# A change to a kernel

A Trainium2 kernel in raw Bass for eight cores. Each change is traced through the code before it is run; then its result is given, and at the end why.

## The inputs

From the reference program:

~~~python
D_MODEL = 1024
BATCH = 8
SEQ = 4096
DEPTH = 1
DEC_BATCH = 128
DEC_SEQ = 8
PAST_LEN = 16384
PAGE_SIZE = 128
MIX_WIDTH = D_MODEL
HG_WIDTH = MIX_WIDTH // 2
HG_EXPAND = 128
HG_HEADS = HG_WIDTH // HG_EXPAND
HG_DK = HG_EXPAND
HG_DV = HG_WIDTH // HG_HEADS
HG_CHUNK = 32
SWA_WIDTH = MIX_WIDTH - HG_WIDTH
SWA_HEAD_DIM = 64
SWA_Q_HEADS = SWA_WIDTH // SWA_HEAD_DIM
SWA_KV_HEADS = 2
SWA_GROUP = SWA_Q_HEADS // SWA_KV_HEADS
WINDOW = 128
SWA_SCALE = SWA_HEAD_DIM ** -0.5
D_FF = 4 * D_MODEL
EPS = 1e-6
IN_SPLITS = (HG_WIDTH, HG_WIDTH, HG_WIDTH, HG_WIDTH,
             SWA_Q_HEADS * SWA_HEAD_DIM, SWA_KV_HEADS * SWA_HEAD_DIM, SWA_KV_HEADS * SWA_HEAD_DIM)
N_IN = sum(IN_SPLITS)
kernel_name = 'hymba_hgrn2_swa_sink_decoder_step'
def setup_inputs(seed: int = 0) -> dict:
    key = jax.random.key(seed)
    ks = jax.random.split(key, 16)
    WB = min(WINDOW, PAST_LEN)
    nrm = jax.random.normal
    f32 = jnp.float32
    return {
        'x_prompt': nrm(ks[0], (BATCH, SEQ, D_MODEL), f32),
        'x_sample': nrm(ks[1], (DEC_BATCH, DEC_SEQ, D_MODEL), f32),
        'state_hgrn': 0.5 * nrm(ks[2], (DEPTH, DEC_BATCH, HG_HEADS, HG_DK, HG_DV), f32),
        'cache_swa_k': nrm(ks[3], (DEPTH, DEC_BATCH, WB, SWA_KV_HEADS, SWA_HEAD_DIM), f32),
        'cache_swa_v': nrm(ks[4], (DEPTH, DEC_BATCH, WB, SWA_KV_HEADS, SWA_HEAD_DIM), f32),
        'ln_mix': 1.0 + 0.02 * nrm(ks[5], (DEPTH, D_MODEL), f32),
        'w_in': nrm(ks[6], (DEPTH, D_MODEL, N_IN), f32) * D_MODEL ** -0.5,
        'lb_logits': 0.1 * nrm(ks[7], (DEPTH + 1, HG_HEADS * HG_DK), f32),
        'hg_norm': 1.0 + 0.02 * nrm(ks[8], (DEPTH, HG_DV), f32),
        'sinks': nrm(ks[9], (DEPTH, SWA_Q_HEADS), f32),
        'w_out': nrm(ks[10], (DEPTH, MIX_WIDTH, D_MODEL), f32) * MIX_WIDTH ** -0.5,
        'ln_mlp': 1.0 + 0.02 * nrm(ks[11], (DEPTH, D_MODEL), f32),
        'w_up': nrm(ks[12], (DEPTH, D_MODEL, D_FF), f32) * D_MODEL ** -0.5,
        'w_down': nrm(ks[13], (DEPTH, D_FF, D_MODEL), f32) * D_FF ** -0.5,
        'ln_final': 1.0 + 0.02 * nrm(ks[14], (D_MODEL,), f32),
    }
~~~

## The kernel

This version passes the check below. Parts that the changes do not touch are left out, as marked.

~~~python
import numpy as np
import concourse.bass as bass
import concourse.mybir as mybir
from concourse.bass_utils import run_bass_kernel_spmd
F32 = mybir.dt.float32
BF16 = mybir.dt.bfloat16
U32 = mybir.dt.uint32
AF = mybir.ActivationFunctionType
ALU = mybir.AluOpType
AXX = mybir.AxisListType.X
NCORES = 8
D = 1024
NT = 32
G = 4
NG = NT // G
SMP = NG
NCH = 24
EPS = 1e-6
NST = 6
NXB = 4
NS0 = 6
NEG = -1.0e30
ZQ, ZG, ZF, ZS, ZV, ZK, WO, WU, WD = 0, 1, 2, 3, 4, 5, 6, 8, 16
FRONT_SLOTS = (0, 1)
MLP_SLOTS = (2, 3, 4, 5)
FIRST_SLOT = {ZF: 5, ZQ: 0, ZG: 1, ZS: 2, ZK: 3, ZV: 4, WO: 6, WO + 1: 7}
LATE_STORE = (WU + 2, WU + 3, WD + 1, WD + 4, WU + 5, WU + 7, WD + 3, WD + 6)
BY_COLUMN = (ZQ, ZG, ZF, ZS) + tuple(range(WU, WD))
class Signal:
    def __init__(self, nc, name, known):
        self.sem = nc.alloc_semaphore(name)
        self.known = known.setdefault(name, {})
        self.n = 0
    def tick(self, key, by=1):
        self.n += by
        self.known[key] = self.n
        return self.sem, by
    def __call__(self, key):
        return self.sem, self.known.get(key, 1)
class Eng:
    def __init__(self, h):
        self.h = h
        self.seen = {}
    def wait_ge(self, sem, v):
        if self.seen.get(sem.name, 0) < v:
            self.h.wait_ge(sem, v)
            self.seen[sem.name] = v
class NS:
    pass
def merge(dense, others):
    out, t, i = [], 0.0, 0
    others = sorted(others, key=lambda o: o[1])
    for s, w in dense:
        while i < len(others) and others[i][1] <= t:
            out.append(others[i][0])
            i += 1
        out.append(s)
        t += w
    return out + [s for s, _ in others[i:]]
def spread(steps, a, b):
    n = max(1, len(steps) - 1)
    return [(s, a + (b - a) * i / n) for i, s in enumerate(steps)]
def attention_steps(g):
    out = []
    for j in range(G + 2):
        p, pp = j - 1, j - 2
        now, before = j < G, 0 <= p < G
        if now:
            out += [("h1", g, j), ("s1", g, j, 0)]
        if before:
            out.append(("s3", g, p, 1))
        if now:
            out.append(("e1", g, j, 0))
        if 0 <= pp < G:
            out.append(("n2T", g, pp))
        if now:
            out += [("s2", g, j, 0), ("s1", g, j, 1)]
        if before:
            out.append(("s4", g, p))
        if now:
            out += [("h2", g, j), ("e1", g, j, 1), ("s3", g, j, 0)]
        if before:
            out += [("out", g, p, 0), ("out", g, p, 1)]
        if now:
            out.append(("h3", g, j))
        if before:
            out.append(("n2", g, p))
        if now:
            out += [("s2", g, j, 1), ("h3b", g, j)]
    return out
def inproj_steps(g):
    nt = 1 if g == SMP else G
    w = 0.45 if g == SMP else 1.73
    a = [((k, g, h), w) for k in ("f", "q", "gg") for h in range(4)]
    b = [(("sq", g, h), w) for h in range(4)] + [(("k", g), w)]
    b += [(("vs", g, j), 0.45) for j in range(nt)] + [(("v", g, j), 1.73) for j in range(nt)]
    return a, b
def gate_steps(g):
    out = []
    for h in range(4):
        out += [("ga", g, h), ("gb", g, h)]
    return out
def mlp_steps(g):
    out = []
    for half in range(2):
        for c in range(4):
            out += [(("up", g, half * 16 + c * 4 + i), 1.73) for i in range(4)]
            if g == NG - 1:
                out += [(("up", SMP, half * 16 + d * 4 + i), 0.45) for d in ([], [0], [1], [2, 3])[c] for i in range(4)]
        for nh in range(2):
            tiles = [(g, j) for j in range(G)] + ([(SMP, 0)] if g == NG - 1 else [])
            out += [(("dn", q, half, nh, j), 3.46) for q, j in tiles]
    return out
def with_fins(steps):
    out, due = [], []
    for s in steps:
# ... lines 117 to 128 left out
    return out
def sample_steps():
    g = SMP
    soft = [("ss1", g, 0), ("se1", g, 0), ("ss2", g, 0), ("ss1", g, 1), ("ssr", g, 0), ("se1", g, 1), ("ss3", g, 0),
            ("ss2", g, 1), ("ssr", g, 1), ("ss3", g, 1)]
    out = [("sct", g, 0), ("sct", g, 1), ("h1", g, 0), ("h2", g, 0)]
    seqs = []
    for q in range(16):
        seqs += [("sqa", g, q), ("sqb", g, q)]
    k = 0
    for s in seqs:
        out.append(s)
        if s[0] == "sqb" and s[2] % 3 and k < len(soft):
            out.append(soft[k])
            k += 1
    return out + soft[k:]
def whole_order():
    order = []
    a, b = inproj_steps(0)
    for j in range(G):
        order.append(("n1", 0, j))
        if j:
            order.append(("n1T", 0, j - 1))
    order.append(("n1T", 0, G - 1))
    order += [s for s, _ in a]
    order += merge(b, spread(gate_steps(0), 2.0, 15.0) + spread([("n1", 1, j) for j in range(G)], 3.0, 12.0))
    a, b = inproj_steps(1)
    norms = [(("n1T", 1, j), 0.6) for j in range(G)]
    first = merge(norms + b + a, spread(attention_steps(0), 0.3, 34.0) + spread(gate_steps(1), 30.0, 38.0))
    order += first
    for g in range(NG):
        other = []
        for j in range(G):
            if g > 0 and g + 2 < NG:
                other.append((("xs", g + 2, j), 5.3))
            if g + 2 < NG:
                other.append((("n1", g + 2, j), 18.0 + 9 * j))
                other.append((("xr", g + 1, j), 20.0 + 9 * j))
                other.append((("n1T", g + 2, j), 22.0 + 9 * j))
            elif g == NG - 2:
                other.append((("xr", g + 1, j), 2.0))
        if g + 2 < NG:
            a, b = inproj_steps(g + 2)
            other += spread(attention_steps(g + 1), 3.0 if g else 9.0, 80.0)
            other += spread([s for s, _ in a], 84.0, 96.0) + spread([s for s, _ in b], 96.5, 108.0)
            other += spread(gate_steps(g + 2), 97.0, 109.0)
        elif g == NG - 2:
            a, b = inproj_steps(SMP)
            other += [(("n1", SMP, 0), 20.0), (("n1T", SMP, 0), 26.0)]
            other += spread(attention_steps(g + 1), 0.5, 56.0)
            other += spread([s for s, _ in a], 58.0, 70.0) + spread([s for s, _ in b], 71.0, 77.0)
            other += spread(gate_steps(SMP), 71.0, 77.0) + spread(sample_steps(), 78.0, 109.5)
        else:
            other += [(("h3s", SMP, 0), 0.5), (("h3", SMP, 0), 2.0), (("h3b", SMP, 0), 4.0), (("out", SMP, 0, 0), 6.0),
                      (("out", SMP, 0, 1), 6.0), (("n2", SMP, 0), 8.0), (("n2T", SMP, 0), 11.5)]
        order += merge(mlp_steps(g), other)
    return with_fins(order)
DENSE = ("f", "q", "gg", "sq", "v", "k", "vs", "out", "up", "dn")
ACT_EVICTS = ("f", "q", "gg", "sq", "v", "k", "up")
INPROJ = ("f", "q", "gg", "sq", "v", "k", "vs")
def chunks_of(s):
    k = s[0]
    if k == "dn":
        return [WD + s[3] * 4 + s[2] * 2, WD + s[3] * 4 + s[2] * 2 + 1]
    return [{"f": ZF, "q": ZQ, "gg": ZG, "sq": ZS, "v": ZV, "k": ZK, "vs": ZK, "out": WO, "up": WU}[k]
            + (s[3] if k == "out" else s[2] // 4 if k == "up" else 0)]
def use_of(s, cid):
    g = s[1]
    if s[0] in INPROJ and g == 1:
        g = 0
    if s[0] in ("up", "dn") and g == SMP:
        g = NG - 1
    return g, cid
def build_program(known):
    nc = bass.Bass("TRN2", target_bir_lowering=False, dynamic_dma_scratch_size=4096)
    order = whole_order()
    def sig(name):
        return Signal(nc, name, known)
    dense = [s for s in order if s[0] in DENSE]
    dpos = {s: i for i, s in enumerate(dense)}
    inproj_last = {s[1]: s for s in dense if s[0] in INPROJ}
    norms = [s for s in order if s[0] in ("n1", "fina")]
# ... lines 211 to 215 left out
    at = {s: i for i, s in enumerate(order)}
    assert len(at) == len(order)
    uses, first_of, last_of = [], {}, {}
    for s in dense:
        for c in chunks_of(s):
            u = use_of(s, c)
            if u not in first_of:
                first_of[u] = s
                uses.append(u)
            last_of[u] = s
    slot_of, before, held = {}, {}, {}
    nf = nm = 0
    for u in uses:
        if u[1] < 8 and u[0] == 0:
            sl = FIRST_SLOT[u[1]]
        elif u[1] < 8:
            sl, nf = FRONT_SLOTS[nf % 2], nf + 1
        else:
            sl, nm = MLP_SLOTS[nm % 4], nm + 1
        slot_of[u], before[u] = sl, held.get(sl)
        held[sl] = u
    nth = {}
    stored, cast = {}, set()
    for u in uses:
        i = nth[u[1]] = nth.get(u[1], -1) + 1
# ... lines 241 to 255 left out
    def xslot(g, j):
        return 8 if g == SMP else (g % 2) * 4 + j
    def sslot(g, j):
        return 8 if g == SMP else ((g + 1) % 2) * 4 + j
    def width(g):
        return 128 if g == SMP else 512
    def tiles_of(g):
        return 1 if g == SMP else G
    def din(name, shape):
        return nc.dram_tensor(name, list(shape), F32, kind="ExternalInput").ap()
    def dout(name, shape):
        return nc.dram_tensor(name, list(shape), F32, kind="ExternalOutput").ap()
# ... lines 268 to 287 left out
    wbf_d = nc.dram_tensor("wbf", [NCH, 128, 4096], BF16).ap()
    def sb(name, shape, dt):
        return nc.alloc_sbuf_tensor("s_" + name, [128] + list(shape), dt)[:]
# ... lines 291 to 304 left out
    sink8 = sb("sink8", [10], F32)
    dl, lb, oml, homl, nhoml, bfm, lnho = (sb(n, [4], F32) for n in ("dl", "lb", "oml", "homl", "nhoml", "bfm", "lnho"))
    XR = nc.alloc_sbuf_tensor("XR", [128, 9 * 2048], BF16)
# ... lines 308 to 312 left out
    xnT_t = nc.alloc_sbuf_tensor("xnT", [128, 4096], BF16)
    hnT = [sb("hnT%d" % i, [8, 512], BF16) for i in range(2)]
# ... lines 315 to 317 left out
    vS = [sb("vS%d" % i, [130], BF16) for i in range(9)]
# ... lines 319 to 321 left out
    aT_t = nc.alloc_sbuf_tensor("aT", [128, 20 * 512], BF16)
    wring = [nc.alloc_sbuf_tensor("wr%d" % i, [128, 4096], BF16)[:] for i in range(6)]
# ... lines 324 to 327 left out
    sg_t = nc.alloc_sbuf_tensor("sg4", [128, 2048], F32)
# ... lines 329 to 336 left out
    P = sb("P", [4, 130], BF16)
    PTp, PTc, O_n = (sb(n, [512], BF16) for n in ("PTp", "PTc", "O_n"))
    U = nc.alloc_sbuf_tensor("U", [128, 20 * 512], BF16)
    def view(t, off, shape):
        ap = t[:, off:off + int(np.prod(shape))]
        if len(shape) == 2:
            ap = ap.rearrange("p (a b) -> p a b", a=shape[0])
        return ap
    def group_buffers(t, TB):
        B = NS()
        B.qtT, B.ktT, B.sgT, B.qsT = (view(t, i * 4 * TB, [4, TB]) for i in range(4))
        B.v_tok = view(t, 16 * TB, [TB // 128, 512])
        return B
# ... lines 350 to 358 left out
    def buf(g):
        return Bs if g == SMP else B0 if g == 0 else B1
    def sg4(g, h):
        TB = width(g)
        return sg_t[:, h * TB:(h + 1) * TB]
    def xnT(g):
        return view(xnT_t, 0, [8, width(g)])
    def hT(g):
        return hnTs if g == SMP else hnT[g % 2]
    def aT(g):
        return view(aT_t, 8192, [16, 128]) if g == SMP else view(aT_t, 0, [16, 512])
    def om_of(g, j):
        return omT[0] if g == SMP else omT[j % 2]
    def pb(i, n=512):
        return nc.alloc_psum_tensor("pb%d" % i, [128, n], F32)[:]
    bank = [pb(i) for i in range(4)]
    OB = bank[3]
    SC = pb(4, 1024)
    Sv = SC.rearrange("p (a b) -> p a b", a=4)
# ... lines 378 to 391 left out
        elif k in ("s2", "ss2"):
            shorts.append(("PT",) + r)
        elif k in ("s3", "ss3"):
# ... lines 395 to 400 left out
    def sbank(u):
        return short[spos[u] % 2]
    def dbank(s):
        return bank[dpos[s] % 3]
    pe_dense, act_dense, dve_dense = sig("pe_dense"), sig("act_dense"), sig("dve_dense")
    pe_short, act_short, dve_short = sig("pe_short"), sig("act_short"), sig("dve_short")
# ... lines 407 to 419 left out
    pool_const, dve_const, act_const, ones_ok = sig("pool_const"), sig("dve_const"), sig("act_const"), sig("ones_ok")
# ... lines 421 to 432 left out
    def dense_evicted(s):
        return act_dense(s) if s[0] in ACT_EVICTS else dve_dense(s)
    def short_evicted(u):
        if u[0] == "P" and u[1] != SMP:
            return st_ok(u[1:])
        return act_short(u) if u[0] in ("T", "M", "OT", "sct") or u[:2] == ("PT", SMP) else dve_short(u)
    def tile_before(g, j):
        return (g, j - 1) if j else (g - 1, G - 1) if g else None
    def halves(g, j):
        return [(g, j, 0), (g, j, 1)]
    softs = [s[1:] for s in order if s[0] in ("s1", "ss1")]
    softpos = {s: i for i, s in enumerate(softs)}
    def soft_before(u):
        i = softpos[u]
        return softs[i - 1] if i else None
    hs4 = [slice(h * 128, (h + 1) * 128) for h in range(4)]
    def bc(ap, n):
        return ap.unsqueeze(2).to_broadcast([128, ap.shape[1], n])
    def bm(ap, a):
        return ap.unsqueeze(1).to_broadcast([128, a, ap.shape[1]])
    def v4(ap):
        return ap.rearrange("p (a b) -> p a b", a=4)
    def owner_before(g):
        return None if g < 2 else g - 1
    def free_group(e, g):
        p = owner_before(g)
        if p is not None:
            e.wait_ge(*pe_S((p, G - 1, 1)))
            e.wait_ge(*pe_O((p, G - 1)))
            e.wait_ge(*pe_short(("P", p, G - 1)))
            e.wait_ge(*om_hg((p, G - 1)))
    def free_om(e, g, j):
        n = g * G + j
        if g == SMP:
            e.wait_ge(*pe_dense(("out", NG - 1, G - 1, 1)))
        elif n >= 2:
            e.wait_ge(*pe_dense(("out", (n - 2) // G, (n - 2) % G, 1)))
    def pe_program():
        e = Eng(nc.tensor)
        mm, tr = nc.tensor.matmul, nc.tensor.transpose
        e.wait_ge(*pool_const("ident"))
        def take_dense(s):
            if dpos[s] >= 3:
                e.wait_ge(*dense_evicted(dense[dpos[s] - 3]))
            return dbank(s)
        def weights(s, cid, part=None):
            u = use_of(s, cid)
            sl = slot_of[u]
            if u in cast:
                e.wait_ge(*c_in[sl][0](u))
                if part != 0:
                    e.wait_ge(*c_in[sl][1](u))
            else:
                e.wait_ge(*w_in[sl](u))
            W = wring[sl]
            if cid == ZK:
                return W[:, 0:2048].rearrange("p (k c) -> p k c", k=8)
            if cid in BY_COLUMN:
                return W.rearrange("p (h k c) -> p h k c", h=4, k=8)
            return W.rearrange("p (k c) -> p k c", k=8)
        def take_short(u):
            if spos[u] >= 2:
                e.wait_ge(*short_evicted(shorts[spos[u] - 2]))
            return sbank(u)
        def by_feature(s, src, h):
            TB = width(s[1])
            bk = take_dense(s)
            W = weights(s, chunks_of(s)[0], h // 2)
            for k in range(8):
                ins = mm(bk[:, 0:TB], lhsT=W[:, h, k, :], rhs=src[:, k, :], start=k == 0, stop=k == 7)
            ins.then_inc(*pe_dense.tick(s))
        def by_token(s, j, W, cols):
            bk = take_dense(s)
            src = xnT(s[1])
            for k in range(8):
                ins = mm(bk[:, 0:cols.stop - cols.start], lhsT=src[:, k, j * 128:(j + 1) * 128], rhs=W[:, k, cols],
                         start=k == 0, stop=k == 7)
            ins.then_inc(*pe_dense.tick(s))
        for s in order:
            k, g = s[0], s[1]
            B, TB = buf(g), width(g)
# ... lines 514 to 519 left out
                    ins = tr(bkb[:, c * 128:(c + 1) * 128], xb[:, c * 128:(c + 1) * 128], ident)
                ins.then_inc(*pe_short.tick(s))
            elif k in ("f", "q", "gg", "sq"):
                e.wait_ge(*dve_short(("n1T", g, tiles_of(g) - 1)))
                by_feature(s, xnT(g), s[2])
            elif k == "k":
                bk = take_dense(s)
                W = weights(s, ZK)
                src = xnT(g)
                for c in range(8):
                    ins = mm(bk[:, 0:TB], lhsT=W[:, c, 0:128], rhs=src[:, c, :], start=c == 0, stop=c == 7)
                ins.then_inc(*pe_dense.tick(s))
            elif k == "v":
                by_token(s, s[2], weights(s, ZV), slice(0, 512))
# ... lines 534 to 536 left out
            elif k == "s1":
# ... lines 538 to 541 left out
                if not (g or j):
                    e.wait_ge(*dve_const(("neg", hf)))
                e.wait_ge(*act_dense(("k", g)))
                e.wait_ge(*act_dense(("sq", g, 3)))
                kT = kTr[g % 2]
                k0 = j * 128 if g or j else (j + 1) * 128
# ... lines 548 to 554 left out
            elif k in ("s2", "ss2"):
                u = ("PT",) + s[1:]
                bkb = take_short(u).bitcast(BF16)
                e.wait_ge(*(p_ok(s[1:]) if k == "s2" else pn_ok(s[1:])))
                for i in range(4):
                    ins = tr(bkb[:, hs4[i]], P[:, i, 0:128], ident)
# ... lines 561 to 631 left out
            elif k == "out":
                j = s[2]
                bk = take_dense(s)
                W = weights(s, chunks_of(s)[0])
# ... lines 636 to 642 left out
                e.wait_ge(*dve_short(("n2T", g, tiles_of(g) - 1)))
                by_feature(s, hT(g), s[2] % 4)
            elif k == "dn":
                half, nh, j = s[2], s[3], s[4]
                bk = take_dense(s)
                for r, cid in enumerate(chunks_of(s)):
                    W = weights(s, cid)
# ... lines 650 to 713 left out
        def square(src, sums, s):
            if squares:
                e.wait_ge(*squares[-1])
            tick = ssq2_ok if s[0] == "n2" else ssq_ok
            act(out=junk, in_=src, func=AF.Square, accum_out=sums).then_inc(*tick.tick(s))
            squares.append(tick(s))
        def norm_stats(s, src, ready):
            i = npos[s]
            ssq, tv, rs = stat[i % NST]
            e.wait_ge(*ready)
            if i >= NST:
                p = norms[i - NST]
                e.wait_ge(*(fin_ok(p) if p[0] == "fina" else dve_normed(p)))
            square(src, ssq[:, 0:1], s)
            e.wait_ge(*ssq_ok(s))
            act(out=tv, in_=ssq, func=AF.Ln, scale=1.0 / D, bias=epsc[:, 0:1]).then_inc(*tv_ok.tick(s))
            e.wait_ge(*tv_ok(s))
            act(out=rs, in_=tv, func=AF.Exp, scale=-0.5).then_inc(*rs_ok.tick(s))
# ... lines 732 to 878 left out
    def dve_program():
# ... lines 880 to 882 left out
        def first_constants():
            e.wait_ge(*small_in("all"))
            tt(out=dl, in0=lbl[:, 0:4], in1=lbl[:, 4:8], op=ALU.subtract).then_inc(*dve_const.tick("dl"))
            v.tensor_scalar(out=sink8, in0=sink, scalar1=8.0, scalar2=None, op0=ALU.mult).then_inc(*dve_const.tick("sink8"))
            for i in range(9):
                v.memset(vS[i], 1.0).then_inc(*dve_const.tick(("vS", i)))
            v.memset(Sv[:, :, 0:128], NEG).then_inc(*dve_const.tick(("neg", 0)))
        def gate_constants():
            e.wait_ge(*act_const("lb"))
            v.tensor_scalar(out=oml, in0=lb, scalar1=1.0, scalar2=None, op0=ALU.add).then_inc(*dve_const.tick("e1"))
            e.wait_ge(*dve_const("e1"))
            v.reciprocal(out=lb, in_=oml).then_inc(*dve_const.tick("lb"))
            e.wait_ge(*dve_const("lb"))
            v.tensor_scalar(out=oml, in0=lb, scalar1=-0.5, scalar2=0.5, op0=ALU.mult, op1=ALU.add).then_inc(*dve_const.tick("ho"))
            e.wait_ge(*dve_const("ho"))
            v.tensor_scalar(out=homl, in0=oml, scalar1=1.0e-30, scalar2=None, op0=ALU.max).then_inc(*dve_const.tick("homl"))
            v.tensor_scalar(out=nhoml, in0=oml, scalar1=-1.0, scalar2=None, op0=ALU.mult).then_inc(*dve_const.tick("nhoml"))
            tt(out=bfm, in0=lb, in1=oml, op=ALU.add).then_inc(*dve_const.tick("all"))
        def scaled_rows(s):
            i = xpos[s]
            xs = xres[sslot(s[1], s[2])]
            e.wait_ge(*lnmix_in("in"))
            e.wait_ge(*rs_ok(s))
            if i >= NXB:
                p = xnbs[i - NXB]
                e.wait_ge(*pe_short((p[0] + "T",) + p[1:]))
            stt(out=xnb[i % NXB], in0=xs, scalar=stat[npos[s] % NST][2][:, 0:1], in1=lnmix, op0=ALU.mult,
                op1=ALU.mult).then_inc(*dve_normed.tick(s))
        def softmax_front(u, view4, sk):
            p = soft_before(u)
            e.wait_ge(*cp_ok(u))
            v.tensor_reduce(out=mx, in_=view4, axis=AXX, op=ALU.max).then_inc(*mx_ok.tick(u))
            e.wait_ge(*mx_ok(u))
            tt(out=mxs, in0=mx, in1=sk, op=ALU.max).then_inc(*mxs_ok.tick(u))
            e.wait_ge(*mxs_ok(u))
            if p is not None:
                e.wait_ge(*p_ok(p))
            tt(out=diff[:, :, 128:129], in0=sk.unsqueeze(2), in1=mxs.unsqueeze(2), op=ALU.subtract)
            tt(out=diff[:, :, 0:128], in0=view4, in1=bc(mxs, 128), op=ALU.subtract).then_inc(*diff_ok.tick(u))
        def sequence_keys(q):
            e.wait_ge(*act_short(("T", SMP, 0)))
            if q >= 2:
                e.wait_ge(*pe_short(("P", SMP, q - 2)))
            else:
                e.wait_ge(*om_hg((NG - 1, G - 1)))
            v.tensor_scalar(out=Bs.ktm[q % 2], in0=kt_tok, scalar1=seqmask[:, q:q + 1], scalar2=None,
                            op0=ALU.mult).then_inc(*ktm_ok.tick(q))
        for s in order:
            k, g = s[0], s[1]
            B, TB, nt = buf(g), width(g), tiles_of(g)
            if s == ("f", 0, 0):
                first_constants()
            elif s == ("f", 0, 2):
                gate_constants()
            elif s == ("up", 0, 12):
                e.wait_ge(*pool_const("mnt"))
                v.tensor_reduce(out=mnew, in_=mnt.rearrange("p (s j) -> p j s", j=8), axis=AXX,
                                op=ALU.max).then_inc(*dve_const.tick("mnew"))
            if k == "n1":
                scaled_rows(s)
# ... lines 943 to 951 left out
            elif k in ("n1T", "n2T"):
                j = s[2]
                e.wait_ge(*pe_short(s))
                if k == "n1T":
                    dst = xnT(g)
                    if g:
                        e.wait_ge(*pe_dense(inproj_last[g - 1]))
                else:
                    dst = hT(g)
                    if 2 <= g < SMP:
                        e.wait_ge(*pe_dense(("up", g - 2, 31)))
                v.tensor_copy(out=dst[:, 0:8, j * 128:(j + 1) * 128],
                              in_=sbank(s).bitcast(BF16).rearrange("p (a b) -> p a b", a=8)).then_inc(*dve_short.tick(s))
                if k == "n2T":
                    c = 8 if g == SMP else xslot(g, j)
                    e.wait_ge(*ssq2_ok(("n2", g, j)))
                    if 2 <= g < SMP:
                        e.wait_ge(*dve_dense(("dn", g - 2, 1, 1, j)))
# ... lines 970 to 986 left out
                e.wait_ge(*eb_ok((g, h)))
                e.wait_ge(*act_dense(("q", g, h)))
                tt(out=B.qtT[:, h, :], in0=B.qtT[:, h, :], in1=Eb[:, 0:TB], op=ALU.mult).then_inc(*qt_ok.tick((g, h)))
            elif k == "vs":
                j = s[2]
                dst = vS[8] if g == SMP else vS[(g * G + j) % 8]
                if 2 <= g < SMP:
                    e.wait_ge(*pe_short(("PV", g - 1, 3, 1)))
                if g == SMP or (g == NG - 1 and j == G - 1):
                    e.wait_ge(*kv_ok(g))
                    src = kvout[:, 128:256]
                else:
                    e.wait_ge(*pe_dense(s))
                    src = dbank(s)[:, 0:128]
                v.tensor_copy(out=dst.rearrange("p (a b) -> p a b", a=2)[:, :, 0:64],
                              in_=src.rearrange("p (a b) -> p a b", a=2)).then_inc(*dve_dense.tick(s))
            elif k == "s1":
                u = s[1:]
                e.wait_ge(*pe_S(u))
                e.wait_ge(*pool_const("all"))
                if u[:2] == (0, 0):
                    e.wait_ge(*dve_const(("neg", s[3])))
                v.copy_predicated(out=Sv[:, :, 0:128], mask=bm(mcur.bitcast(U32), 4),
                                  data=Sv[:, :, 128:256]).then_inc(*cp_ok.tick(u))
                softmax_front(u, Sv[:, :, 0:128], sink8[:, 4 * s[3]:4 * s[3] + 4])
                if u == (0, 0, 0):
                    e.wait_ge(*diff_ok(u))
                    v.memset(Sv[:, :, 0:128], NEG).then_inc(*dve_const.tick(("neg", 1)))
            elif k == "s2":
                u = s[1:]
                p = soft_before(u)
# ... lines 1018 to 1027 left out
                tt(out=v4(PTp), in0=pt, in1=bm(maskp, 4), op=ALU.mult)
                tt(out=v4(PTc), in0=pt, in1=bm(maskc, 4), op=ALU.mult).then_inc(*dve_short.tick(("PT",) + u))
            elif k == "s3":
                u = s[1:]
# ... lines 1032 to 1036 left out
                if p is not None:
                    e.wait_ge(*dve_short(("PV",) + p))
                tt(out=den, in0=pv[:, :, 64], in1=es[hf], op=ALU.add).then_inc(*den_ok.tick(u))
                e.wait_ge(*den_ok(u))
# ... lines 1041 to 1096 left out
            elif k == "up":
# ... lines 1098 to 1105 left out
                elif g != SMP:
                    e.wait_ge(*pe_dense(("dn", g - 1, 1, 1, G - 1)))
                r = rl[uppos[s] % 2]
                tt(out=aT(g)[:, fl % 16, :], in0=r[:, 0:TB], in1=r[:, 0:TB], op=ALU.mult).then_inc(*sq_ok.tick((g, fl)))
            elif k == "dn":
# ... lines 1111 to 1113 left out
                if half:
                    e.wait_ge(*dve_dense(("dn", g, 0, nh, j)))
                e.wait_ge(*pe_dense(s))
                c = slice(nh * 512, (nh + 1) * 512)
                stt(out=xres[i][:, c], in0=dbank(s), scalar=rs2[:, i:i + 1], in1=xres[i][:, c], op0=ALU.mult,
# ... lines 1119 to 1128 left out
            elif k == "sqb":
# ... lines 1130 to 1133 left out
                e.wait_ge(*s0b_ok(q))
                tt(out=S0[q % NS0], in0=sbank(u), in1=S0[q % NS0], op=ALU.add).then_inc(*dve_short.tick(u))
            elif k == "ss1":
                u = s[1:]
                e.wait_ge(*pe_S(u))
                e.wait_ge(*dve_const("mnew"))
                sv = v4(SC[:, 0:512])
                v.copy_predicated(out=sv[:, :, 0:8], mask=bm(mnew.bitcast(U32), 4),
                                  data=SC[:, 512:544].rearrange("p (a b) -> p a b", a=4)).then_inc(*cp_ok.tick(u))
                softmax_front(u, sv, sink8[:, 8 + s[2]:9 + s[2]].to_broadcast([128, 4]))
            elif k == "se1":
                u = s[1:]
                e.wait_ge(*p_ok(u))
                v.tensor_reduce(out=den, in_=P[:, :, 0:129], axis=AXX, op=ALU.add).then_inc(*den_ok.tick(u))
                e.wait_ge(*den_ok(u))
                v.reciprocal(out=rden, in_=den).then_inc(*rden_ok.tick(u))
# ... lines 1150 to 1160 left out
            elif k == "ssr":
# ... lines 1162 to 1165 left out
                tt(out=PTn.rearrange("p (s g i) -> p s g i", s=16, g=4),
                   in0=sbank(("R",) + u).rearrange("p (s g i) -> p s g i", s=16, g=4),
                   in1=swm.unsqueeze(2).to_broadcast([128, 16, 4, 8]), op=ALU.mult).then_inc(*dve_short.tick(("R",) + u))
            elif k == "ss3":
                kv = s[2]
# ... lines 1171 to 1174 left out
                v.tensor_copy(out=om_of(g, 0)[rows, 4:8, :].rearrange("p g (s i) -> p s g i", i=8),
                              in_=sbank(u)[rows, :].rearrange("p (s g i) -> p s g i", s=16, g=4)).then_inc(*dve_short.tick(u))
    def pool_program():
        e = Eng(nc.gpsimd)
        p = nc.gpsimd
        GE, SEL = ALU.is_ge, p.affine_select
        def build(ap, name, *cuts, value=1.0):
            p.memset(ap, value).then_inc(*pool_const.tick((name, 0)))
            for i, (pat, base, cm, op, fill) in enumerate(cuts):
                e.wait_ge(*pool_const((name, i)))
                SEL(out=ap, in_=ap, pattern=pat, base=base, channel_multiplier=cm, compare_op=op,
                    fill=fill).then_inc(*pool_const.tick(name if i + 1 == len(cuts) else (name, i + 1)))
        def cast_load(u):
            cid, sl = u[1], slot_of[u]
            b = before[u]
            if b is not None:
                e.wait_ge(*pe_dense(last_of[b]))
                if stored[b[1]] == b:
                    e.wait_ge(*w_out[sl](b))
            n = 1024 if cid == ZK else 2048
            for h in range(2):
                p.dma_start(out=wring[sl][:, h * n:(h + 1) * n],
                            in_=wall_d[cid][:, h * n:(h + 1) * n]).then_inc(*c_in[sl][h].tick(u, 16))
# ... lines 1198 to 1211 left out
        def sample_constants():
            build(seqmask, "seqmask", ([[-8, 16]], 0, 1, GE, 0.0), ([[8, 16]], 7, -1, GE, 0.0))
            build(swm, "swm", ([[8, 16], [1, 8]], 0, -1, GE, 0.0), ([[-8, 16], [0, 8]], 0, 1, GE, 0.0))
            build(mold, "mold", ([[-1, 8]], -1, 1, GE, 0.0))
        def new_masks():
            build(mnt, "mnt", ([[-8, 16], [-1, 8]], 0, 1, GE, 0.0), ([[8, 16], [0, 8]], 7, -1, GE, 0.0))
            build(rsel, "rsel", ([[0, 16], [-1, 8]], 0, 1, ALU.not_equal, 1.0), value=0.0)
        def state_rows(q):
            e.wait_ge(*s0_in[q % NS0](q))
            if q >= 2:
                e.wait_ge(*pe_O((SMP, "q", q - 2)))
            p.tensor_copy(out=Bs.S0b[q % 2], in_=S0[q % NS0]).then_inc(*s0b_ok.tick(q))
        for s in order:
            k, g = s[0], s[1]
            B, TB = buf(g), width(g)
# ... lines 1227 to 1248 left out
            elif k == "h3b":
                j = s[2]
                e.wait_ge(*t1_ok((g, j)))
                for h in range(4):
                    e.wait_ge(*act_dense(("gg", g, h)))
                free_om(e, g, j)
                cs = slice(0, 128) if g == SMP else slice(j * 128, (j + 1) * 128)
# ... lines 1256 to 1261 left out
            elif k == "sqb":
                q = s[2]
                for h in range(4):
                    e.wait_ge(*dec_ok((g, h)))
                e.wait_ge(*dve_short(("P", g, q)))
                d = decs.rearrange("p (h s) -> p h s", h=4)[:, :, q]
                p.tensor_tensor(out=v4(S0[q % NS0]), in0=v4(S0[q % NS0]), in1=bc(d, 128),
                                op=ALU.mult).then_inc(*snew_ok.tick(q))
            if s == ("f", SMP, 0):
                free_group(e, SMP)
                for i in range(4):
                    sl = slice(4 * i, 4 * i + 4)
                    p.dma_start(out=Bs.ckb[:, sl, :], in_=ck_d[sl].rearrange("s k c -> k s c")).then_inc(*ck_in[i].tick("in", 16))
                for i in range(4):
                    sl = slice(4 * i, 4 * i + 4)
                    p.dma_start(out=Bs.cvb[:, sl, :], in_=cv_d[sl].rearrange("s k c -> k s c")).then_inc(*cv_in[i].tick("in", 16))
    def sp_program():
        e = Eng(nc.sync)
        dma = nc.sync.dma_start
        def stage_x(g, j):
            i = sslot(g, j)
            if g >= 3:
                e.wait_ge(*y_out[i]((g - 3, j)))
            elif g == 2:
                e.wait_ge(*pe_dense(("out", 0, G - 1, 1)))
                e.wait_ge(*w_out[6]((0, WO)))
                e.wait_ge(*w_out[7]((0, WO + 1)))
            n = g * G + j
            dma(out=xres[i], in_=x_d[n * 128:(n + 1) * 128, :]).then_inc(*x_in[i].tick(("s", g, j), 16))
        def residual_x(g, j):
            i = xslot(g, j)
            if g + 1 < NG:
                e.wait_ge(*dve_normed(("n1", g + 1, j)))
            else:
                e.wait_ge(*y_out[i]((g - 2, j)))
            n = g * G + j
            dma(out=xres[i], in_=x_d[n * 128:(n + 1) * 128, :]).then_inc(*x_in[i].tick(("r", g, j), 16))
        def load_w(u):
            cid, sl = u[1], slot_of[u]
            b = before[u]
            if b is not None:
                e.wait_ge(*pe_dense(last_of[b]))
                if stored[b[1]] == b:
                    e.wait_ge(*w_out[sl](b))
            f = stored[cid]
            e.wait_ge(*w_out[slot_of[f]](f))
            n = 2048 if cid == ZK else 4096
            dma(out=wring[sl][:, 0:n], in_=wbf_d[cid][:, 0:n]).then_inc(*w_in[sl].tick(u, 16))
        def store_w(u):
            cid, sl = u[1], slot_of[u]
            e.wait_ge(*c_in[sl][0](u))
            e.wait_ge(*c_in[sl][1](u))
            n = 2048 if cid == ZK else 4096
            dma(out=wbf_d[cid][:, 0:n], in_=wring[sl][:, 0:n]).then_inc(*w_out[sl].tick(u, 16))
# ... lines 1316 to 1371 left out
    def load_state(e, dma, q):
        i = q % NS0
        if q >= NS0:
            e.wait_ge(*ss_out[i](q - NS0))
        else:
            for h in range(4):
                e.wait_ge(*kt_ok((NG - 1, h)))
            e.wait_ge(*pe_dense(inproj_last[NG - 1]))
        dma(out=S0[i].rearrange("p (h v) -> p h v", h=4),
            in_=st_d[q].rearrange("h d v -> d h v")).then_inc(*s0_in[i].tick(q, 16))
# ... lines 1382 to 1387 left out
def _by_row(a):
    return np.ascontiguousarray(a.reshape(8, 128, a.shape[1]).transpose(1, 0, 2)).reshape(128, -1)
def _by_column(a):
    return np.ascontiguousarray(a.reshape(8, 128, 4, 128).transpose(1, 2, 0, 3)).reshape(128, -1)
def _build_wall(w_in, w_out, w_up, w_down):
    zq, zf, zi, zg = w_in[:, 0:512], w_in[:, 512:1024], w_in[:, 1024:1536], w_in[:, 1536:2048]
    sq, sk, sv = w_in[:, 2048:2560], w_in[:, 2560:2688], w_in[:, 2688:2816]
# ... lines 1395 to 1436 left out
def kernel(x_prompt, x_sample, state_hgrn, cache_swa_k, cache_swa_v, ln_mix, w_in, lb_logits, hg_norm, sinks,
# ... lines 1438 to 1444 left out
    R = res.results
# ... lines 1446 to 1452 left out
    vs = np.concatenate([R[c]["vs"].reshape(16, 128, 2, 64) for c in range(NCORES)], axis=0)[None]
# ... lines 1454 to 1456 left out
~~~

## The check

Each version is built for the chip and then run in the instruction-level simulator with its race detector on. The run must end, and the outputs must be finite and agree with the reference within bounds. A version can fail by a data race, a semaphore race, a deadlock, NaN or inf, wrong values, a read of memory that it has not written, or a refusal by the build. The simulator fills memory that was never written with NaN and refuses most reads of bytes that still belong to an earlier tile.

## Change 1, to the kernel above

~~~diff
--- before.py
+++ after.py
@@ -23,7 +23,7 @@
 ZQ, ZG, ZF, ZS, ZV, ZK, WO, WU, WD = 0, 1, 2, 3, 4, 5, 6, 8, 16
 FRONT_SLOTS = (0, 1)
 MLP_SLOTS = (2, 3, 4, 5)
-FIRST_SLOT = {ZF: 5, ZQ: 0, ZG: 1, ZS: 2, ZK: 3, ZV: 4, WO: 6, WO + 1: 7}
+FIRST_SLOT = {ZF: 5, ZQ: 0, ZG: 1, ZS: 4, ZK: 3, ZV: 2, WO: 6, WO + 1: 7}
 LATE_STORE = (WU + 2, WU + 3, WD + 1, WD + 4, WU + 5, WU + 7, WD + 3, WD + 6)
 BY_COLUMN = (ZQ, ZG, ZF, ZS) + tuple(range(WU, WD))
 class Signal:
@@ -60,41 +60,28 @@
 def spread(steps, a, b):
     n = max(1, len(steps) - 1)
     return [(s, a + (b - a) * i / n) for i, s in enumerate(steps)]
-def attention_steps(g):
+LINEAR = (("h1", 0.0), ("h2", 3.5), ("h3", 6.9), ("h3b", 8.7))
+SOFTMAX = (("s1", 0, 0.1), ("m1", 0, 1.75), ("e1", 0, 3.5), ("s2", 0, 5.2), ("s1", 1, 5.3), ("m1", 1, 7.0), ("s3", 0, 8.6),
+           ("e1", 1, 8.7), ("s2", 1, 10.4), ("s3", 1, 13.9), ("s4", 15.7))
+CLOSING = (("out", 0, 19.0), ("out", 1, 19.0), ("n2", 20.8), ("n2T", 24.2))
+def tile_steps(table, g, j, t, scale=1.0):
+    return [((r[0], g, j) + r[1:-1], t + scale * r[-1]) for r in table]
+def attention_steps(g, t, pitch):
     out = []
-    for j in range(G + 2):
-        p, pp = j - 1, j - 2
-        now, before = j < G, 0 <= p < G
-        if now:
-            out += [("h1", g, j), ("s1", g, j, 0)]
-        if before:
-            out.append(("s3", g, p, 1))
-        if now:
-            out.append(("e1", g, j, 0))
-        if 0 <= pp < G:
-            out.append(("n2T", g, pp))
-        if now:
-            out += [("s2", g, j, 0), ("s1", g, j, 1)]
-        if before:
-            out.append(("s4", g, p))
-        if now:
-            out += [("h2", g, j), ("e1", g, j, 1), ("s3", g, j, 0)]
-        if before:
-            out += [("out", g, p, 0), ("out", g, p, 1)]
-        if now:
-            out.append(("h3", g, j))
-        if before:
-            out.append(("n2", g, p))
-        if now:
-            out += [("s2", g, j, 1), ("h3b", g, j)]
+    for j in range(G):
+        for table in (LINEAR, SOFTMAX, CLOSING):
+            out += tile_steps(table, g, j, t + j * pitch)
     return out
 def inproj_steps(g):
     nt = 1 if g == SMP else G
     w = 0.45 if g == SMP else 1.73
-    a = [((k, g, h), w) for k in ("f", "q", "gg") for h in range(4)]
-    b = [(("sq", g, h), w) for h in range(4)] + [(("k", g), w)]
-    b += [(("vs", g, j), 0.45) for j in range(nt)] + [(("v", g, j), 1.73) for j in range(nt)]
-    return a, b
+    p = {k: [((k, g, h), w) for h in range(4)] for k in ("f", "q", "gg", "sq")}
+    p["k"] = [(("k", g), w)]
+    p["vs"] = [(("vs", g, j), 0.45) for j in range(nt)]
+    p["v"] = [(("v", g, j), 1.73) for j in range(nt)]
+    return p
+def timed(steps, a, b):
+    return spread([s for s, _ in steps], a, b)
 def gate_steps(g):
     out = []
     for h in range(4):
@@ -144,18 +131,24 @@
     return out + soft[k:]
 def whole_order():
     order = []
-    a, b = inproj_steps(0)
+    p = inproj_steps(0)
     for j in range(G):
         order.append(("n1", 0, j))
         if j:
             order.append(("n1T", 0, j - 1))
     order.append(("n1T", 0, G - 1))
-    order += [s for s, _ in a]
-    order += merge(b, spread(gate_steps(0), 2.0, 15.0) + spread([("n1", 1, j) for j in range(G)], 3.0, 12.0))
-    a, b = inproj_steps(1)
-    norms = [(("n1T", 1, j), 0.6) for j in range(G)]
-    first = merge(norms + b + a, spread(attention_steps(0), 0.3, 34.0) + spread(gate_steps(1), 30.0, 38.0))
-    order += first
+    dense = p["sq"] + p["k"] + p["vs"] + p["f"] + p["q"] + p["v"] + p["gg"]
+    other = spread([("n1", 1, j) for j in range(G)], 12.0, 21.0) + spread(gate_steps(0), 26.0, 42.0)
+    p = inproj_steps(1)
+    t = sum(w for _, w in dense)
+    for j in range(G):
+        dense += [(("n1T", 1, j), 0.6)] + p["vs"][j:j + 1] + p["v"][j:j + 1]
+        other += tile_steps(SOFTMAX, 0, j, 11.0 + 9.5 * j, 0.85)
+        other += tile_steps(LINEAR, 0, j, t + 6.5 + 7.5 * j, 0.9)
+        other += tile_steps(CLOSING, 0, j, t + 7.5 * j - 1.0)
+    dense += p["k"] + p["sq"] + p["f"] + p["q"] + p["gg"]
+    other += spread(gate_steps(1), t + 32.0, t + 40.0)
+    order += merge(dense, other)
     for g in range(NG):
         other = []
         for j in range(G):
@@ -168,16 +161,19 @@
             elif g == NG - 2:
                 other.append((("xr", g + 1, j), 2.0))
         if g + 2 < NG:
-            a, b = inproj_steps(g + 2)
-            other += spread(attention_steps(g + 1), 3.0 if g else 9.0, 80.0)
-            other += spread([s for s, _ in a], 84.0, 96.0) + spread([s for s, _ in b], 96.5, 108.0)
-            other += spread(gate_steps(g + 2), 97.0, 109.0)
+            p = inproj_steps(g + 2)
+            other += attention_steps(g + 1, 3.0 if g else 8.0, 19.5 if g else 18.5)
+            other += timed(p["f"], 66.0, 71.0) + timed(p["q"] + p["gg"], 73.0, 86.0)
+            other += timed(p["sq"] + p["k"] + p["vs"] + p["v"], 88.0, 108.0)
+            other += spread(gate_steps(g + 2), 88.0, 108.0)
         elif g == NG - 2:
-            a, b = inproj_steps(SMP)
-            other += [(("n1", SMP, 0), 20.0), (("n1T", SMP, 0), 26.0)]
-            other += spread(attention_steps(g + 1), 0.5, 56.0)
-            other += spread([s for s, _ in a], 58.0, 70.0) + spread([s for s, _ in b], 71.0, 77.0)
-            other += spread(gate_steps(SMP), 71.0, 77.0) + spread(sample_steps(), 78.0, 109.5)
+            p = inproj_steps(SMP)
+            other += [(("n1", SMP, 0), 3.0), (("n1T", SMP, 0), 9.0)]
+            other += timed(p["f"], 12.0, 15.0) + timed(p["k"] + p["vs"], 20.0, 21.0)
+            other += attention_steps(g + 1, 1.0, 12.5)
+            other += timed(p["q"], 48.5, 51.0) + timed(p["gg"], 52.0, 54.0) + timed(p["sq"], 60.0, 62.0)
+            other += timed(p["v"], 65.0, 65.0)
+            other += spread(gate_steps(SMP), 52.5, 64.0) + spread(sample_steps(), 67.0, 109.5)
         else:
             other += [(("h3s", SMP, 0), 0.5), (("h3", SMP, 0), 2.0), (("h3b", SMP, 0), 4.0), (("out", SMP, 0, 0), 6.0),
                       (("out", SMP, 0, 1), 6.0), (("n2", SMP, 0), 8.0), (("n2T", SMP, 0), 11.5)]
@@ -368,6 +364,8 @@
     def aT(g):
         return view(aT_t, 8192, [16, 128]) if g == SMP else view(aT_t, 0, [16, 512])
     def om_of(g, j):
+        if g == 0:
+            return hnT[1][:, :, j * 128:(j + 1) * 128]
         return omT[0] if g == SMP else omT[j % 2]
     def pb(i, n=512):
         return nc.alloc_psum_tensor("pb%d" % i, [128, n], F32)[:]
@@ -465,7 +463,7 @@
         n = g * G + j
         if g == SMP:
             e.wait_ge(*pe_dense(("out", NG - 1, G - 1, 1)))
-        elif n >= 2:
+        elif n >= G + 2:
             e.wait_ge(*pe_dense(("out", (n - 2) // G, (n - 2) % G, 1)))
     def pe_program():
         e = Eng(nc.tensor)
@@ -502,6 +500,7 @@
                 ins = mm(bk[:, 0:TB], lhsT=W[:, h, k, :], rhs=src[:, k, :], start=k == 0, stop=k == 7)
             ins.then_inc(*pe_dense.tick(s))
         def by_token(s, j, W, cols):
+            e.wait_ge(*dve_short(("n1T", s[1], j)))
             bk = take_dense(s)
             src = xnT(s[1])
             for k in range(8):
@@ -523,6 +522,7 @@
                 e.wait_ge(*dve_short(("n1T", g, tiles_of(g) - 1)))
                 by_feature(s, xnT(g), s[2])
             elif k == "k":
+                e.wait_ge(*dve_short(("n1T", g, tiles_of(g) - 1)))
                 bk = take_dense(s)
                 W = weights(s, ZK)
                 src = xnT(g)
@@ -908,10 +908,11 @@
                 e.wait_ge(*pe_short((p[0] + "T",) + p[1:]))
             stt(out=xnb[i % NXB], in0=xs, scalar=stat[npos[s] % NST][2][:, 0:1], in1=lnmix, op0=ALU.mult,
                 op1=ALU.mult).then_inc(*dve_normed.tick(s))
-        def softmax_front(u, view4, sk):
-            p = soft_before(u)
+        def softmax_maximum(u, view4):
             e.wait_ge(*cp_ok(u))
             v.tensor_reduce(out=mx, in_=view4, axis=AXX, op=ALU.max).then_inc(*mx_ok.tick(u))
+        def softmax_shift(u, view4, sk):
+            p = soft_before(u)
             e.wait_ge(*mx_ok(u))
             tt(out=mxs, in0=mx, in1=sk, op=ALU.max).then_inc(*mxs_ok.tick(u))
             e.wait_ge(*mxs_ok(u))
@@ -930,7 +931,7 @@
         for s in order:
             k, g = s[0], s[1]
             B, TB, nt = buf(g), width(g), tiles_of(g)
-            if s == ("f", 0, 0):
+            if s == ("sq", 0, 0):
                 first_constants()
             elif s == ("f", 0, 2):
                 gate_constants()
@@ -958,7 +959,9 @@
                         e.wait_ge(*pe_dense(inproj_last[g - 1]))
                 else:
                     dst = hT(g)
-                    if 2 <= g < SMP:
+                    if g == 1:
+                        e.wait_ge(*pe_dense(("out", 0, G - 1, 1)))
+                    elif 2 <= g < SMP:
                         e.wait_ge(*pe_dense(("up", g - 2, 31)))
                 v.tensor_copy(out=dst[:, 0:8, j * 128:(j + 1) * 128],
                               in_=sbank(s).bitcast(BF16).rearrange("p (a b) -> p a b", a=8)).then_inc(*dve_short.tick(s))
@@ -990,6 +993,7 @@
             elif k == "vs":
                 j = s[2]
                 dst = vS[8] if g == SMP else vS[(g * G + j) % 8]
+                e.wait_ge(*dve_const(("vS", 8)))
                 if 2 <= g < SMP:
                     e.wait_ge(*pe_short(("PV", g - 1, 3, 1)))
                 if g == SMP or (g == NG - 1 and j == G - 1):
@@ -1008,7 +1012,10 @@
                     e.wait_ge(*dve_const(("neg", s[3])))
                 v.copy_predicated(out=Sv[:, :, 0:128], mask=bm(mcur.bitcast(U32), 4),
                                   data=Sv[:, :, 128:256]).then_inc(*cp_ok.tick(u))
-                softmax_front(u, Sv[:, :, 0:128], sink8[:, 4 * s[3]:4 * s[3] + 4])
+                softmax_maximum(u, Sv[:, :, 0:128])
+            elif k == "m1":
+                u = s[1:]
+                softmax_shift(u, Sv[:, :, 0:128], sink8[:, 4 * s[3]:4 * s[3] + 4])
                 if u == (0, 0, 0):
                     e.wait_ge(*diff_ok(u))
                     v.memset(Sv[:, :, 0:128], NEG).then_inc(*dve_const.tick(("neg", 1)))
@@ -1140,7 +1147,8 @@
                 sv = v4(SC[:, 0:512])
                 v.copy_predicated(out=sv[:, :, 0:8], mask=bm(mnew.bitcast(U32), 4),
                                   data=SC[:, 512:544].rearrange("p (a b) -> p a b", a=4)).then_inc(*cp_ok.tick(u))
-                softmax_front(u, sv, sink8[:, 8 + s[2]:9 + s[2]].to_broadcast([128, 4]))
+                softmax_maximum(u, sv)
+                softmax_shift(u, sv, sink8[:, 8 + s[2]:9 + s[2]].to_broadcast([128, 4]))
             elif k == "se1":
                 u = s[1:]
                 e.wait_ge(*p_ok(u))
@@ -1267,7 +1275,7 @@
                 d = decs.rearrange("p (h s) -> p h s", h=4)[:, :, q]
                 p.tensor_tensor(out=v4(S0[q % NS0]), in0=v4(S0[q % NS0]), in1=bc(d, 128),
                                 op=ALU.mult).then_inc(*snew_ok.tick(q))
-            if s == ("f", SMP, 0):
+            if s == ("q", SMP, 0):
                 free_group(e, SMP)
                 for i in range(4):
                     sl = slice(4 * i, 4 * i + 4)
~~~

### Trace

**Step 1. The hunks, in order.**
- `FIRST_SLOT`: ZS moves to wring slot 4 and ZV to slot 2.
- `attention_steps(g, t, pitch)`: steps now carry explicit times from `LINEAR`, `SOFTMAX`, `CLOSING`; a new step `m1` appears.
- `inproj_steps` returns a dict; `timed` spreads a list.
- `whole_order`, first part: dense order sq, k, vs, f, q, v, gg for group 0; group 1 interleaved with `n1T`.
- `whole_order`, group loop: new times for in-projection, attention and gates.
- `om_of`: group 0 uses slices of `hnT[1]`; `free_om` starts at `n >= G + 2`.
- PE: `n1T` waits added in `by_token` and `k`.
- DVE: `softmax_front` is split into `softmax_maximum` and `softmax_shift`; `first_constants` moves to `("sq", 0, 0)`; `n2T` of group 1 waits; `vs` waits on `("vS", 8)`.
- Pool: the `ckb`/`cvb` loads move to `("q", SMP, 0)`.

**Step 2. First slots.** MLP uses rotate over slots 2, 3, 4, 5. The first WU use gets slot 2, now held by (0, ZV). `use_of` maps group 1 to use 0, so the last readers are v(1,3), k(1), sq(1,3), f(1,3), in dense order. All stand before the first `up` in the order, since `mlp_steps(0)` is merged afterwards. Slots 2, 3, 4, 5 therefore free up in the order in which they are asked for. This closes.

**Step 3. The first merge.** Group 0 dense weights sum to 6.92 + 1.73 + 1.8 + 6.92 + 6.92 + 6.92 + 6.92 = 38.13 = t. s1(0,0,0) stands at 11 + 0.085, after sq (6.92) and k (8.65), so PE's `act_dense(("k", g))` and `act_dense(("sq", g, 3))` name earlier steps.
n1T(1,0) follows gg(0,3), which is `inproj_last[0]`; its DVE wait on that step is met. v(1,0) comes after n1T(1,0), and `e.wait_ge(*dve_short(("n1T", s[1], j)))` covers the tile it reads.
out(0,3) stands at 38.13 + 22.5 − 1 + 19 = 78.63, after h3b(0,3) at 74.96 and s4(0,3) at 52.85. No wait of this part points forward among the printed lines.

**Step 4. The split softmax.** Could s1 of the next half overwrite `mx` before m1 reads it? Tile 0 runs s1 11.09, m1 12.49, s1(half 1) 15.5, m1 16.95; tile 1 begins at 20.59. m1 always precedes the next s1. With the tightest pitch, 12.5, m1(half 1) is at +7.0 and the next s1 at +12.6. `softmax_shift` still waits `mx_ok(u)`.
The NEG refill for (0,0,1) is issued in m1(0,0,0) after `diff_ok`, before s1(0,0,1) in the order; PE waits `dve_const(("neg", hf))`. Closed.

**Step 5. `hnT[1]` as om of group 0.** The slice is [128, 8, 128]; four tiles are disjoint. The next writer of `hnT[1]` is n2T of group 1, and `e.wait_ge(*pe_dense(("out", 0, G - 1, 1)))` stands before its copy. In `free_om`, n = 4 and 5 are the first users of `omT[0]` and `omT[1]`; n = 6 waits for out(1,0,1), the reader of n = 4. These close.

**Step 6. Front slots in the group loop.** The deciding line is `slot_of[u], before[u] = sl, held.get(sl)` with `FRONT_SLOTS[nf % 2]` for every use with chunk below 8 and group not 0. WO = 6 and WO + 1 = 7 are such chunks, so from group 1 on they share slots 0 and 1 with the in-projection chunks.

Loop trip g = 0: `attention_steps(1, 8.0, 18.5)`. CLOSING puts out(1,j) at 8 + 18.5j + 19:
- j = 0: 27.0
- j = 1: 45.5
- j = 2: 64.0
- j = 3: 82.5

The in-projection of group 2 is `timed(p["f"], 66.0, 71.0)`, then q and gg from 73.0 to 86.0.

`merge` sorts the others by time, so f(2,0) at 66.0 precedes out(1,3,0) at 82.5. The two steps stay in that order in `order`, which every engine follows.

Slot numbers by first use: (1, WO) takes nf = 0, slot 0; (1, WO+1) takes nf = 1, slot 1; (2, ZF) takes nf = 2, slot 0. So `before[(2, ZF)]` is (1, WO), and `last_of[(1, WO)]` is out(1,3,0).

**Step 7. Does a wait tie these together?** Question: can f(2,0) start without out(1,3,0)? On PE, `by_feature` calls `weights`, which does `e.wait_ge(*w_in[sl](u))`, or `c_in[sl]` for a cast use. Either load begins with `e.wait_ge(*pe_dense(last_of[b]))`, in `load_w` and in `cast_load` alike. So:
- PE at f(2,0) waits for the load of (2, ZF) into slot 0.
- That load waits for `pe_dense` to reach the tick of out(1,3,0).
- out(1,3,0) is a PE instruction later in the same stream.

The Trainium skill states that TensorE's matmuls start and complete in program order, with only weight loads pulled ahead; out(1,3,0) cannot pass f(2,0). The semaphore value for (2, ZF) counts one load beyond (1, WO) on that slot, so an earlier load does not meet it. The cycle is closed.

The former code spread attention over 9.0 to 80.0 and started f at 84.0, so every `out` of the group preceded the first f. That ordering has gone.

**Step 8. Middle and last trips.** For 0 < g < 6, out(g+1,3) stands at 3 + 58.5 + 19 = 80.5 against f at 66.0: the same cycle. For g = 6, k(SMP) is at 20.0, out(7,0,·) at 1 + 19 = 20.0, vs(SMP,0) at 21.0. ZF and ZK take the two front slots, then WO and WO+1 follow; WO+1 needs ZK's slot, whose last reader is vs at 21.0, behind out(7,0,1). Another cycle, never reached.

**Step 9. Remaining places.** Moving the Pool loads to `("q", SMP, 0)` at 48.5 puts `free_group(e, SMP)` after 48.5; it waits for group 7 owners (`owner_before(8)` = 7). s3(7,3,1) is at 1 + 37.5 + 13.9 = 52.4, later than 48.5. Pool waits ahead there; whether its left-out neighbours feed that tile is not printed, and nothing rests on it. Left-out parts of `pool_program`, `sp_program` and `with_fins` do not alter `slot_of`.

**Step 10. Weighing.** The front-slot cycle of steps 6 and 7 holds on every schedule, since it follows from program order on PE alone. It is met in the first trip of the group loop, after a first phase whose printed waits close. No race or wrong value was found ahead of it. The expected outcome is that PE stops at f(2,0) and the run never ends.

Verdict before the run: it deadlocks (chance of passing: 3 in 100).

### Result

The version deadlocked.

~~~text
DeadlockException: Deadlock detected!
simulate(): machine quiescent with 5 timeline(s) still parked — deadlock:
  Core 0: SP waits for PE, PE waits for SP.
  Core 0: SP is stuck at I-18636 (EventSemaphore, just before kernel.py:1317): pe_dense (Sem100) is 95 and must be >= 102. PE I-1734 (Matmult, kernel.py:500) would add 1, but comes 8 instructions after I-1726, where PE is stuck; 609 more instructions would add to it.
  Core 0: PE is stuck at I-1726 (EventSemaphore, just before kernel.py:500): w_in0 (Sem176) is 16 and must be >= 48. SP I-18637 (DMACopy, kernel.py:1317) would add 16, but comes 1 instruction after I-18636, where SP is stuck; 27 more instructions would add to it.
  Core 0: PL is stuck at I-18222 (EventSemaphore, just before kernel.py:1255): st_ok (Sem123) is 7 and must be >= 8. DVE I-14932 (TensorScalarPtr, kernel.py:1086) would add 1, but comes 6 instructions after I-14926, where DVE is stuck; 24 more instructions would add to it.
  Core 0: ACT is stuck at I-11822 (EventSemaphore, just before kernel.py:756): pe_dense (Sem100) is 95 and must be >= 96. PE I-1734 (Matmult, kernel.py:500) would add 1, but comes 8 instructions after I-1726, where PE is stuck; 609 more instructions would add to it.
  Core 0: DVE is stuck at I-14926 (EventSemaphore, just before kernel.py:1086): pe_short (Sem103) is 83 and must be >= 84. PE I-1750 (Matmult, kernel.py:624) would add 1, but comes 24 instructions after I-1726, where PE is stuck; 297 more instructions would add to it.
~~~

## Trying a fix

Steps 6 to 8 found it. PE's 95 puts it at f(2,0), wanting `w_in0` 48. SP's 102 is f(2,3), so SP is likely issuing (2, ZG) ahead of (2, ZF), whose slot out(1,3,0) holds. With these slots, out(1,3,0) must precede f(2,0), and likewise in the middle trips; the SMP trip repeats the slip at vs, q, gg.

~~~diff
--- before.py
+++ after.py
@@ -163,5 +163,5 @@
         if g + 2 < NG:
             p = inproj_steps(g + 2)
-            other += attention_steps(g + 1, 3.0 if g else 8.0, 19.5 if g else 18.5)
+            other += attention_steps(g + 1, 3.0 if g else 8.0, 12.5)
             other += timed(p["f"], 66.0, 71.0) + timed(p["q"] + p["gg"], 73.0, 86.0)
             other += timed(p["sq"] + p["k"] + p["vs"] + p["v"], 88.0, 108.0)
@@ -170,9 +170,9 @@
             p = inproj_steps(SMP)
             other += [(("n1", SMP, 0), 3.0), (("n1T", SMP, 0), 9.0)]
-            other += timed(p["f"], 12.0, 15.0) + timed(p["k"] + p["vs"], 20.0, 21.0)
+            other += timed(p["f"], 12.0, 15.0) + timed(p["k"] + p["vs"], 19.0, 19.5)
             other += attention_steps(g + 1, 1.0, 12.5)
-            other += timed(p["q"], 48.5, 51.0) + timed(p["gg"], 52.0, 54.0) + timed(p["sq"], 60.0, 62.0)
+            other += timed(p["q"], 58.0, 59.5) + timed(p["gg"], 60.0, 61.5) + timed(p["sq"], 62.0, 64.0)
             other += timed(p["v"], 65.0, 65.0)
-            other += spread(gate_steps(SMP), 52.5, 64.0) + spread(sample_steps(), 67.0, 109.5)
+            other += spread(gate_steps(SMP), 60.5, 66.0) + spread(sample_steps(), 67.0, 109.5)
         else:
             other += [(("h3s", SMP, 0), 0.5), (("h3", SMP, 0), 2.0), (("h3b", SMP, 0), 4.0), (("out", SMP, 0, 0), 6.0),
~~~

With pitch 12.5 the last `out` stands at 64.5 or 59.5, before f at 66.0. In the SMP trip vs at 19.5 precedes out(7,0,0) at 20.0, and q at 58.0 follows out(7,3,1) at 57.5; the gates follow q. Each front slot then has its last reader before its next user. No buffer or count is added. The residual loads still precede their `out` steps. Later trips never ran, so a hidden race or left-out wait is the main risk. Chance of passing: 72 in 100.

The patched version passed the check.

The run confirms that the lowered pitch and the moved SMP steps together remove the deadlock; no hunk was tested alone, and the patched version was not run on a chip. It cures the fault and keeps f at 66.0. It gives up the attention pitches 18.5 and 19.5, and in the SMP trip the early q at 48.5, gg at 52.0 and gates at 52.5. The order of SP's loads was a guess at left-out lines.

## Why change 1 failed

The deciding rule comes from the code: a slot's load waits for the last reader of its former holder, so that reader must precede the new holder's first reader in PE's own stream. `load_w` and `cast_load` both begin with that wait, and `FRONT_SLOTS[nf % 2]` assigns slots without looking at it.

In the passing kernel, attention ended at 80.0 and f began at 84.0, so the spacing alone kept the rule.

By the Trainium skill's hang guide, unsatisfiable semaphore waits hang a chip too (not run).

The trace in hindsight. Steps 6 and 7 decided it, and both hold on the slot and the times.

Step 7 is false in "counts one load beyond (1, WO) on that slot": the count asked for is two loads beyond. The step also follows only ZF's own load, while SP stands at another one.

Step 4 is false in "the tightest pitch, 12.5": the first merge uses 9.5, giving m1 of half 1 at +5.95 and the next s1 at +9.585, still in order.

Step 8's cycles were never reached. The step also left out q(SMP) at 48.5 and gg(SMP) at 52.0, which stood before the last `out` at 57.5.

Step 9 has no support for "Pool waits ahead there", and the lines that tick `pe_O` and `om_hg` are left out: `free_group` waits on `pe_S`, `pe_O`, `("P", p, G - 1)` and `om_hg`, and no printed line ties any of these to s3. The `pe_S` it names is the one DVE awaits in s1(7,3,1), at 43.8, and group 7's linear steps end at 47.2, both before 48.5. The patched version keeps the Pool loads at q but moves q to 58.0, so its run does not test the place at 48.5.

To carry over. When a change reorders steps over buffers assigned round-robin, check for each assignment that the former holder's last reader precedes the new holder's first reader in the consuming engine's program order.
